# A change to a kernel

A Trainium2 kernel in Tile. Each change is traced through the code before it is run; then its result is given, and at the end why.

## The inputs

From the reference program:

~~~python
D_MODEL = 1024
BATCH = 1
SEQ = 256
DEPTH = 1
CHUNK = 64
MEM_LEN = 256
Q_BLOCK = 128
EPS = 1e-6
RET_HEADS = 4
RET_DK = D_MODEL // RET_HEADS
RET_DV = 2 * RET_DK
RET_THETA_BASE = 10000.0
DIFF_HEADS = 8
DIFF_DK = D_MODEL // (2 * DIFF_HEADS)
DIFF_DV = 2 * DIFF_DK
ROPE_THETA = 500000.0
ROT_DIM = DIFF_DK // 4
LAMBDA_INIT_SCALE = 0.1
MEM_HEADS = 4
MEM_DH = D_MODEL // MEM_HEADS
D_FF = 2816
N_BRANCHES = 3
RET_QK_W = RET_HEADS * RET_DK
RET_V_W = RET_HEADS * RET_DV
DIFF_QK_W = DIFF_HEADS * 2 * DIFF_DK
DIFF_V_W = DIFF_HEADS * DIFF_DV
MEM_Q_W = MEM_HEADS * MEM_DH
GATE_W = N_BRANCHES * D_MODEL
IN_SPLITS = (RET_QK_W, RET_QK_W, RET_V_W, RET_V_W, DIFF_QK_W, DIFF_QK_W, DIFF_V_W, MEM_Q_W, GATE_W)
D_IN = int(sum(IN_SPLITS))
IN_OFFSETS = tuple(int(o) for o in np.cumsum(IN_SPLITS)[:-1])
kernel_name = "hybrid_retention_diffattn_memory_macaron"
~~~

The reference program's inputs, by name, type and shape:

~~~text
x: float32 [1, 256, 1024]
mem: float32 [1, 256, 1024]
positions: int32 [1, 256]
ffn1_norm: float32 [1, 1024]
ffn1_w_gate: float32 [1, 1024, 2816]
ffn1_w_up: float32 [1, 1024, 2816]
ffn1_w_down: float32 [1, 2816, 1024]
mix_norm: float32 [1, 1024]
w_in: float32 [1, 1024, 13312]
b_gate: float32 [1, 3072]
ret_w_o: float32 [1, 2048, 1024]
diff_q_norm: float32 [1, 64]
diff_k_norm: float32 [1, 64]
diff_lambda_q1: float32 [1, 64]
diff_lambda_k1: float32 [1, 64]
diff_lambda_q2: float32 [1, 64]
diff_lambda_k2: float32 [1, 64]
diff_subln: float32 [1, 128]
diff_w_o: float32 [1, 1024, 1024]
mem_norm: float32 [1, 1024]
mem_w_kv: float32 [1, 1024, 2048]
mem_q_norm: float32 [1, 256]
mem_k_norm: float32 [1, 256]
mem_w_o: float32 [1, 1024, 1024]
w_out: float32 [1, 1024, 1024]
ffn2_norm: float32 [1, 1024]
ffn2_w_gate: float32 [1, 1024, 2816]
ffn2_w_up: float32 [1, 1024, 2816]
ffn2_w_down: float32 [1, 2816, 1024]
final_norm: float32 [1, 1024]
~~~

## The kernel

This version passes the check below.

~~~python
import math
from contextlib import ExitStack, nullcontext
import numpy as np
import concourse.bass as bass
import concourse.tile as tile
from concourse import mybir
from concourse.masks import make_identity
from concourse._compat import with_exitstack
F32 = mybir.dt.float32
F32R = mybir.dt.float32r
I32 = mybir.dt.int32
AF = mybir.ActivationFunctionType
ALU = mybir.AluOpType
AX = mybir.AxisListType.X
PSUM = bass.MemoryType.PSUM
P = 128
D = 1024
S = 256
NT = S // P
KT = D // P
FF = 2816
NPAIR = FF // 256
EPS = 1e-6
RH, RDK, RDV = 4, 256, 512
DH, DDK, DDV = 8, 64, 128
MH, MDH = 4, 256
ROT = 16
CHUNK = 64
LAM_INIT = 0.8 - 0.6 * math.exp(-0.0)
O_RQ, O_RK, O_RV, O_RG = 0, 1024, 2048, 4096
O_DQ, O_DK, O_DV, O_MQ, O_G = 6144, 7168, 8192, 9216, 10240
NEG = -1e30
LEAD = S + 1 + 512
WARM = 10
MAGIC = 12582912.0
TWO_PI = 2.0 * math.pi
def _pieces():
    out, rest = [], TWO_PI
    for step in (2.0 ** -8, 2.0 ** -19, 2.0 ** -30):
        c = math.floor(rest / step) * step
        out.append(c)
        rest -= c
    out.append(rest)
    return out
C1, C2, C3, C4 = _pieces()
@with_exitstack
def layer_kernel(ctx, tc, a):
    nc = tc.nc
    V, A, G, T = nc.vector, nc.scalar, nc.gpsimd, nc.tensor
    keep = tc.keep_in_program_order
    cp = ctx.enter_context(tc.tile_pool(name="cp", bufs=1))
    gp = ctx.enter_context(tc.tile_pool(name="gp", bufs=12))
    wp = ctx.enter_context(tc.tile_pool(name="wp", bufs=3))
    tp = ctx.enter_context(tc.tile_pool(name="tp", bufs=14))
    sp = ctx.enter_context(tc.tile_pool(name="sp", bufs=24))
    pp = ctx.enter_context(tc.tile_pool(name="pp", bufs=4, space=PSUM))
    cnt = [0]
    def nm(s):
        cnt[0] += 1
        return f"{s}_{cnt[0]}"
    def big(shape, dt=F32, n="g"):
        return gp.tile([P] + shape, dt, tag="g", name=nm(n))
    def mid(shape, dt=F32, n="t"):
        return tp.tile([P] + shape, dt, tag="t", name=nm(n))
    def small(n, nme="s"):
        return sp.tile([P, n], F32, tag="s", name=nm(nme))
    def const(shape, n, dt=F32):
        return cp.tile([P] + shape, dt, tag=n, name=n)
    def psj(shape):
        return pp.tile([P] + shape, F32, tag="pj", name=nm("pj"))
    def psa(shape):
        return pp.tile([P] + shape, F32, tag="at", name=nm("at"))
    lanes = []
    def tick():
        for lane in list(lanes):
            if next(lane, None) is None:
                lanes.remove(lane)
    def start(*gens):
        def chain():
            for g in gens:
                for _ in g:
                    yield 1
        lanes.append(chain())
    def finish():
        while lanes:
            tick()
    def wchunk(w, k0, kt, n0, n, deint=False, parts=1):
        shape = [kt, n]
        raw = wp.tile([P] + shape, F32, tag="raw", name=nm("raw"))
        hi = wp.tile([P] + shape, F32R, tag="hi", name=nm("hi"))
        lo = wp.tile([P] + shape, F32R, tag="lo", name=nm("lo"))
        src = w[k0 * P:(k0 + kt) * P, n0:n0 + n].rearrange("(k p) n -> p k n", p=P)
        step = kt // parts
        for q in range(parts):
            c = slice(q * step, (q + 1) * step)
            nc.sync.dma_start(raw[:, c, :], src[:, c, :])
        for q in range(parts):
            c = slice(q * step, (q + 1) * step)
            rv, hv, lv = raw[:, c, :], hi[:, c, :], lo[:, c, :]
            hb = hv.bitcast(F32)
            if deint:
                rv = rv.rearrange("p k (i e) -> p k e i", e=2)
                hv, lv, hb = (v.rearrange("p k (e i) -> p k e i", e=2) for v in (hv, lv, hb))
            A.copy(hv, rv)
            h = step // 2
            for e in (slice(0, h), slice(h, step)):
                V.tensor_sub(lv[:, e], rv[:, e], hb[:, e])
        return hi, lo
    class Pair:
        def __init__(self, n):
            self.t = [big([KT // 2, 2, S], F32R, n) for _ in range(2)]
        def both(self, k):
            return self.t[k // 4][:, k % 4, :, :]
        def part(self, i, k0, k1):
            return self.t[k0 // 4][:, k0 % 4:(k1 - 1) % 4 + 1, i, :]
        def hi(self, k0, k1):
            return self.part(0, k0, k1)
        def lo(self, k0, k1):
            return self.part(1, k0, k1)
        def h(self, k):
            return self.t[k // 4][:, k % 4, 0, :]
        def l(self, k):
            return self.t[k // 4][:, k % 4, 1, :]
    def mm_s(ps, w, xT, ks=(0, KT), first=True, last=True, turns=True):
        hi, lo = w
        k0, k1 = ks
        def upper(nt):
            for k in range(k0, k1):
                T.matmul(ps[nt], hi[:, k, nt * P:(nt + 1) * P], xT.both(k), start=(first and k == k0), stop=False,
                         skip_group_check=True)
        def lower(nt):
            for k in range(k0, k1):
                T.matmul(ps[nt][:, 0, :], lo[:, k, nt * P:(nt + 1) * P], xT.h(k), start=False,
                         stop=(last and k == k1 - 1), skip_group_check=True)
        for f, nt in ((upper, 0), (lower, 0), (upper, 1), (lower, 1)) if turns else (
                (upper, 0), (upper, 1), (lower, 0), (lower, 1)):
            f(nt)
    def joined(ps):
        o = mid([2, S], F32, "jo")
        for nt in range(2):
            A.copy(o[:, nt, :], ps[nt][:, 1, :])
            V.tensor_add(o[:, nt, :], ps[nt][:, 0, :], o[:, nt, :])
        return o
    def mm_b(ps, w, xT, t, k0, kt, first, last, c0=0, n=512):
        hi, lo = w
        tk = slice(t * P, (t + 1) * P)
        c = slice(c0, c0 + n)
        for k in range(kt):
            T.matmul(ps, xT.h(k0 + k)[:, tk], hi[:, k, c], start=(first and k == 0), stop=False)
            T.matmul(ps, xT.l(k0 + k)[:, tk], hi[:, k, c], start=False, stop=False)
        for k in range(kt):
            T.matmul(ps, xT.h(k0 + k)[:, tk], lo[:, k, c], start=False, stop=(last and k == kt - 1))
    def mm3(o, terms):
        n = 3 * len(terms)
        i = 0
        for ah, al, bh, bl in terms:
            for l, r in ((ah, bh), (ah, bl), (al, bh)):
                T.matmul(o, l, r, start=(i == 0), stop=(i == n - 1))
                i += 1
    def proj_b(w, n0, xT):
        ps = [psj([512]) for _ in range(NT)]
        for half in range(2):
            wc = wchunk(w, half * 4, 4, n0, 512)
            for t in range(NT):
                mm_b(ps[t], wc, xT, t, half * 4, 4, half == 0, half == 1)
            if half == 0:
                tick()
        return ps
    def proj_s(w, n0, xT, deint=False, alloc=None):
        ps = [(alloc or psj)([2, S]) for _ in range(2)]
        wc = wchunk(w, 0, KT, n0, 256, deint)
        mm_s(ps, wc, xT, turns=alloc is not None)
        return joined(ps)
    st = {}
    expo = const([8], "expo")
    def pow_rstd(ms, n, out=None):
        r = small(n, "rstd") if out is None else out
        G.tensor_tensor(r, ms, expo[:, :n], ALU.pow)
        return r
    def rstd_of(ss, n, count, out=None):
        ms = small(n, "ms")
        V.tensor_scalar(ms, ss, 1.0 / count, EPS, ALU.mult, ALU.add)
        return pow_rstd(ms, n, out)
    def rows_to_free(r, alloc):
        dg = mid([NT, P], F32, "dg")
        ps = alloc([S])
        for t in range(NT):
            st["dg"] = V.tensor_scalar_mul(dg[:, t, :], ident, r[:, t:t + 1]).ins
            keep(T.matmul(ps[:, t * P:(t + 1) * P], ones, dg[:, t, :], start=True, stop=True))
        rb = mid([S], F32, "rb")
        V.tensor_copy(rb, ps)
        return rb
    def split_gain(src, col, hi, lo):
        i = A.activation(hi, src, AF.Copy, scale=col)
        return i, V.scalar_tensor_tensor(lo, src, col, hi.bitcast(F32), ALU.mult, ALU.subtract)
    NCOL = a["cols"].shape[1]
    vcol = const([NCOL], "vcol")
    A.preload_act_table(AF.Silu)
    G_MQ, G_MK, G_SUB, G_DQ, G_MIX, G_MEM, G_F2 = 0, 2, 4, 5, 7, 15, 23
    def col(i):
        return vcol[:, i:i + 1]
    ident = const([P], "ident")
    ones = const([P], "ones")
    def transpose(out, in_):
        T.transpose(out, in_, ident)
    lead = [big([2, LEAD], F32, "lead") for _ in range(KT // 2)]
    lsrc = a["lead"].rearrange("p (k c) -> p k c", c=LEAD)
    cut = S + 1 + 256
    nc.sync.dma_start(lead[0][:, 0, 0:cut], lsrc[:, 0, 0:cut])
    nc.sync.dma_start(lead[0].rearrange("p k c -> p (k c)")[:, cut:], a["lead"][:, cut:2 * LEAD])
    for k in (2, 3):
        nc.sync.dma_start(lead[1][:, k - 2, :], lsrc[:, k, :])
    for q in (2, 3):
        nc.sync.dma_start(lead[q], lsrc[:, 2 * q:2 * q + 2, :])
    V.memset(ones, 1.0)
    V.memset(expo, -0.5)
    warm = psa([P])
    for i in range(WARM):
        T.matmul(warm, ones, ones, start=True, stop=True)
    make_identity(nc, ident)
    def split_rows(xr, g0):
        p = Pair("xp")
        for k in range(KT):
            split_gain(xr[:, k, :], col(g0 + k), p.h(k), p.l(k))
        return p
    class Hidden:
        def __init__(self, hi, lo):
            self.hi, self.lo = hi, lo
        def h(self, k):
            return self.hi[:, k, :]
        def l(self, k):
            return self.lo[:, k, :]
    def ffn(xT, w, rb, hooks, first, alloc, end=None):
        wg, wu, wd = w
        acc = []
        state = {}
        def hidden(sg, av):
            rv = state["rb"].unsqueeze(1).broadcast_to([P, 2, S])
            V.tensor_mul(sg, sg, rv)
            A.activation(sg, sg, AF.Silu)
            V.tensor_mul(av, av, sg)
            ah = mid([2, S], F32R, "ah")
            al = mid([2, S], F32R, "al")
            A.copy(ah, av)
            V.tensor_sub(al, av, ah.bitcast(F32))
            return Hidden(ah, al)
        def gate_up(j, alloc=None):
            return proj_s(wg, j * 256, xT, alloc=alloc), proj_s(wu, j * 256, xT, alloc=alloc)
        raw = [first, gate_up(1, alloc)]
        state["rb"] = rb()
        ready = [hidden(*p) for p in raw]
        for j in range(NPAIR):
            aT = ready.pop(0)
            if j in hooks:
                hooks[j]()
            if j == 0:
                with tc.issue_after(st["dg"]):
                    ready.append(hidden(*gate_up(j + 2)))
            elif j + 2 < NPAIR:
                ready.append(hidden(*gate_up(j + 2)))
            wc = wchunk(wd, 2 * j, 2, 0, D)
            if j == 0:
                acc = [[psa([512]) for _ in range(2)] for _ in range(NT)]
            if end and j == NPAIR - 2:
                held = wc, aT
                continue
            if end and j == NPAIR - 1:
                for t, c0, n in end:
                    ps = acc[t][c0 // 512][:, 0:n] if c0 % 512 == 0 else psj([n])
                    fresh = c0 % 512 != 0
                    mm_b(ps, *held, t, 0, 2, fresh, False, c0, n)
                    mm_b(ps, wc, aT, t, 0, 2, False, True, c0, n)
                acc.append(ps)
                continue
            for t in range(NT):
                for hf in range(2):
                    mm_b(acc[t][hf], wc, aT, t, 0, 2, j == 0, j == NPAIR - 1, hf * 512)
        return acc
    def resid(x, acc, t, hf, scale=0.5):
        c = slice(hf * 512, (hf + 1) * 512)
        return V.scalar_tensor_tensor(x[:, t, c], acc[t][hf], scale, x[:, t, c], ALU.mult, ALU.add)
    rows = const([288], "rows")
    gqk = const([2], "gqk")
    nlam = const([1], "nlam")
    cosT = const([2, S], "cosT")
    sinT = const([2, S], "sinT")
    dtab = const([NT, 2, 2, ROT], "dtab")
    rinv = const([1], "rinv")
    dinv = const([8], "dinv")
    dgain = rows[:, 0:32].rearrange("p (i d) -> p i d", d=ROT)
    lamr = rows[:, 32:288].rearrange("p (i d) -> p i d", d=DDK)
    def vcols():
        keep(G.dma_start(vcol, a["cols"]))
        keep(V.tensor_scalar_mul(col(G_SUB), col(G_SUB), 1.0 - LAM_INIT))
        keep(V.memset(vcol[0:ROT, G_DQ:G_DQ + 2], 1.0))
        keep(V.memset(vcol[64:64 + ROT, G_DQ:G_DQ + 2], 1.0))
        keep(V.tensor_mul(gqk, vcol[:, G_MQ:G_MQ + 2], vcol[:, G_MK:G_MK + 2]))
    def sincos(ang, n, cos_out, sin_out):
        n0 = mid([n], F32, "n0")
        n1 = mid([n], F32, "n1")
        n2 = mid([n], F32, "n2")
        def turns():
            V.tensor_scalar(n0, ang, 1.0 / TWO_PI, MAGIC, ALU.mult, ALU.add)
            V.tensor_scalar_sub(n0, n0, MAGIC)
        def take(*terms):
            for m, c in terms:
                V.scalar_tensor_tensor(ang, m, -c, ang, ALU.mult, ALU.add)
        turns()
        V.tensor_scalar_add(n2, n0, MAGIC * 2.0 ** 20)
        V.tensor_scalar_sub(n2, n2, MAGIC * 2.0 ** 20)
        V.tensor_sub(n0, n0, n2)
        V.tensor_scalar_add(n1, n0, MAGIC * 2.0 ** 12)
        V.tensor_scalar_sub(n1, n1, MAGIC * 2.0 ** 12)
        take((n2, C1), (n2, C2), (n1, C1), (n1, C2), (n2, C3))
        turns()
        take((n0, C1), (n0, C2), (n1, C3), (n2, C4), (n0, C3), (n1, C4), (n0, C4))
        turns()
        take((n0, C1), (n0, C2), (n0, C3 + C4))
        lim = 3.1415925
        V.tensor_scalar(ang, ang, lim, -lim, ALU.min, ALU.max)
        A.activation(sin_out, ang, AF.Sin)
        V.tensor_scalar_mul(n0, ang, -1.0)
        V.tensor_max(ang, ang, n0)
        V.tensor_scalar(ang, ang, -1.0, math.pi / 2, ALU.mult, ALU.add)
        A.activation(cos_out, ang, AF.Sin)
    def tables_ret():
        pi = mid([S], I32, "pi")
        keep(G.dma_start(pi, a["positions"].partition_broadcast(P)))
        keep(G.dma_start(rinv, a["c_rinv"]))
        keep(G.dma_start(dinv, a["c_dinv"].partition_broadcast(P)))
        keep(G.dma_start(rows[:, 0:288], a["rows"].partition_broadcast(P)))
        ang = mid([S], F32, "ang")
        V.tensor_copy(ang, pi)
        V.tensor_scalar_mul(ang, ang, rinv)
        sincos(ang, S, cosT[:, 0, :], sinT[:, 0, :])
        V.tensor_copy(cosT[:, 1, :], cosT[:, 0, :])
        V.tensor_scalar_mul(sinT[:, 1, :], sinT[:, 0, :], -1.0)
    def tables_diff():
        pc = small(2, "pc")
        pci = const([2], "pci", I32)
        keep(G.dma_start(pci, a["positions"].rearrange("(t p) -> p t", p=P)))
        V.tensor_copy(pc, pci)
        ang2 = small(16, "ang2")
        for t in range(NT):
            V.tensor_scalar_mul(ang2[:, t * 8:(t + 1) * 8], dinv, pc[:, t:t + 1])
        cs = small(16, "cs")
        sn = small(16, "sn")
        sincos(ang2, 16, cs, sn)
        for t in range(NT):
            for i in range(2):
                c8 = cs[:, t * 8:(t + 1) * 8]
                s8 = sn[:, t * 8:(t + 1) * 8]
                V.tensor_mul(dtab[:, t, i, 0, 0:8], c8, dgain[:, i, 0:8])
                V.tensor_mul(dtab[:, t, i, 0, 8:16], c8, dgain[:, i, 8:16])
                V.scalar_tensor_tensor(dtab[:, t, i, 1, 0:8], s8, -1.0, dgain[:, i, 8:16], ALU.mult, ALU.mult)
                V.tensor_mul(dtab[:, t, i, 1, 8:16], s8, dgain[:, i, 0:8])
    def lam():
        pr = mid([2, DDK], F32, "pr")
        V.tensor_mul(pr, lamr[:, 0:4:2, :], lamr[:, 1:4:2, :])
        sm = small(2, "sm")
        V.reduce_sum(sm, pr, axis=AX)
        A.activation(sm, sm, AF.Exp)
        V.tensor_sub(nlam, sm[:, 1:2], sm[:, 0:1])
        V.tensor_scalar_add(nlam, nlam, -LAM_INIT)
    x = big([NT, D], F32, "x")
    def first_ffn1():
        pg, pu = ([psa([2, S]) for _ in range(2)] for _ in range(2))
        xT = Pair("xp")
        w = [[wp.tile([P, KT // 2, 512], F32R, tag=n, name=nm(n)) for n in ("hi", "lo")] for _ in range(2)]
        def split_w(k, c):
            hi, lo = (v[:, k % 4, c] for v in w[k // 4])
            raw = lead[k // 2][:, k % 2, S + 1:][:, c]
            keep(A.copy(hi, raw))
            keep(V.tensor_sub(lo, raw, hi.bitcast(F32)))
        def mm(ps, k, c0):
            hi, lo = (v[:, k % 4, c0:c0 + 256] for v in w[k // 4])
            for nt in range(2):
                T.matmul(ps[nt], hi[:, nt * P:(nt + 1) * P], xT.both(k), start=(k == 0), stop=False,
                         skip_group_check=True)
            for nt in range(2):
                T.matmul(ps[nt][:, 0, :], lo[:, nt * P:(nt + 1) * P], xT.h(k), start=False, stop=(k == KT - 1),
                         skip_group_check=True)
        for k in range(KT):
            blk = lead[k // 2][:, k % 2, :]
            for i in split_gain(blk[:, 0:S], blk[:, S:S + 1], xT.h(k), xT.l(k)):
                keep(i)
            for c in ((slice(0, 256), slice(256, 512)) if k == 0 else (slice(0, 512),)):
                split_w(k, c)
            mm(pg, k, 0)
            mm(pu, k, 256)
        st["xT"] = xT
        return joined(pg), joined(pu)
    def stats1():
        xv = a["x"].rearrange("(t p) d -> p t d", p=P)
        for t in range(NT):
            nc.sync.dma_start(x[:, t, :], xv[:, t, :])
        return token_rstd(psa, "half1")
    def token_rstd(alloc, name, behind=None):
        ss = small(NT, "ss")
        j = big([NT, D], F32, "sq")
        with tc.issue_after(behind) if behind else nullcontext():
            for t in range(NT):
                A.activation(j[:, t, :], x[:, t, :], AF.Square, accum_out=ss[:, t:t + 1])
        r = rstd_of(ss, NT, D)
        rb = rows_to_free(r, alloc)
        st[name] = const([NT], name)
        V.tensor_scalar_mul(st[name], r, 0.5)
        return rb
    def mem_load():
        mt = big([KT, S], F32, "memT")
        nc.sync.dma_start(mt, a["memT"].rearrange("(k p) t -> p k t", p=P))
        m = big([NT, D], F32, "mem")
        nc.sync.dma_start(m, a["mem"].rearrange("(t p) d -> p t d", p=P))
        st["mem"], st["mt"] = m, mt
    def mem_norm():
        m = st["mem"]
        ss = small(NT, "ss")
        for t in range(NT):
            A.activation(m[:, t, :], m[:, t, :], AF.Square, accum_out=ss[:, t:t + 1])
        memr = const([NT], "memr")
        rstd_of(ss, NT, D, out=memr)
        memr2 = const([NT], "memr2")
        V.tensor_mul(memr2, memr, memr)
        st["memr"], st["memr2"] = memr, memr2
        st["memT"] = split_rows(st["mt"], G_MEM)
    hooks = {1: vcols, 2: tables_ret, 3: tables_diff, 5: mem_load, 7: mem_norm}
    w1s = (a["ffn1_w_gate"], a["ffn1_w_up"], a["ffn1_w_down"])
    pgu = first_ffn1()
    acc = ffn(st["xT"], w1s, stats1, hooks, pgu, psj)
    hT = Pair("hp")
    def mix_norm():
        xs = big([NT, D], F32, "xs")
        for t in range(NT):
            for hf in range(2):
                resid(x, acc, t, hf, st["half1"][:, t:t + 1])
            ss = small(1, "ss")
            A.activation(xs[:, t, :], x[:, t, :], AF.Square, accum_out=ss)
            r = rstd_of(ss, 1, D)
            V.tensor_scalar_mul(xs[:, t, :], x[:, t, :], r)
        lam()
        yield 1
        yield 1
        for q in range(4):
            ps = psa([2, S])
            for k in range(2):
                for t in range(NT):
                    transpose(ps[:, k, t * P:(t + 1) * P], xs[:, t, (2 * q + k) * P:(2 * q + k + 1) * P])
            for k in range(2):
                kk = 2 * q + k
                split_gain(ps[:, k, :], col(G_MIX + kk), hT.h(kk), hT.l(kk))
            if q == 1:
                yield 1
    start(mix_norm())
    tick()
    memT = st["memT"]
    w_in = a["w_in"]
    w_kv = a["mem_w_kv"]
    def group_stats(ps, ss, n, width):
        for i in range(n):
            j = mid([width], F32, "junk")
            A.activation(j, ps[:, i * width:(i + 1) * width], AF.Square, accum_out=ss[:, i:i + 1])
    mk = big([NT, D], F32, "mk")
    mkh = big([MH, 2, S], F32R, "mkh")
    mkl = big([MH, 2, S], F32R, "mkl")
    def mem_kT():
        yield 1
        yield 1
        for h in range(MH):
            ps = psa([2, S])
            for d in range(2):
                for t in range(NT):
                    transpose(ps[:, d, t * P:(t + 1) * P], mk[:, t, h * MDH + d * P:h * MDH + (d + 1) * P])
            for d in range(2):
                split_gain(ps[:, d, :], gqk[:, d:d + 1], mkh[:, h, d, :], mkl[:, h, d, :])
            yield 1
    for b in range(2):
        ps = proj_b(w_kv, b * 512, memT)
        for t in range(NT):
            ss = small(2, "ss")
            group_stats(ps[t], ss, 2, MDH)
            V.tensor_scalar_mul(ss, ss, st["memr2"][:, t:t + 1])
            r = rstd_of(ss, 2, MDH)
            V.tensor_scalar_mul(r, r, st["memr"][:, t:t + 1])
            for i in range(2):
                c = slice(b * 512 + i * MDH, b * 512 + (i + 1) * MDH)
                V.tensor_scalar_mul(mk[:, t, c], ps[t][:, i * MDH:(i + 1) * MDH], r[:, i:i + 1])
        tick()
    start(mem_kT())
    mvh = big([NT, D], F32R, "mvh")
    mvl = big([NT, D], F32R, "mvl")
    for b in range(2):
        ps = proj_b(w_kv, D + b * 512, memT)
        for t in range(NT):
            c = slice(b * 512, (b + 1) * 512)
            split_gain(ps[t], st["memr"][:, t:t + 1], mvh[:, t, c], mvl[:, t, c])
        tick()
    def diff_nat(off, which):
        nat = big([NT, D], F32, "dn")
        for b in range(2):
            ps = proj_b(w_in, off + b * 512, hT)
            for t in range(NT):
                sq = mid([512], F32, "sq")
                A.activation(sq, ps[t], AF.Square)
                ss = small(8, "ss")
                V.reduce_sum(ss, sq.rearrange("p (g d) -> p g d", d=DDK), axis=AX)
                r = rstd_of(ss, 8, DDK)
                V.tensor_mul(
                    nat[:, t, b * 512:(b + 1) * 512].rearrange("p (g d) -> p g d", d=DDK),
                    ps[t].rearrange("p (g d) -> p g d", d=DDK),
                    r.unsqueeze(2).broadcast_to([P, 8, DDK]),
                )
            tick()
        return nat
    def diff_T(nat, which, oT):
        for t in range(NT):
            v = nat[:, t, :].rearrange("p (g d) -> p g d", d=DDK)
            t1 = mid([16, ROT], F32, "r1")
            t2 = mid([16, ROT], F32, "r2")
            ca = dtab[:, t, which, 0, :].unsqueeze(1).broadcast_to([P, 16, ROT])
            sa = dtab[:, t, which, 1, 0:8].unsqueeze(1).broadcast_to([P, 16, 8])
            sb = dtab[:, t, which, 1, 8:16].unsqueeze(1).broadcast_to([P, 16, 8])
            V.tensor_mul(t1, v[:, :, 0:ROT], ca)
            V.tensor_mul(t2[:, :, 0:8], v[:, :, 8:16], sa)
            V.tensor_mul(t2[:, :, 8:16], v[:, :, 0:8], sb)
            V.tensor_add(v[:, :, 0:ROT], t1, t2)
        yield 1
        yield 1
        for h2 in range(DH // 2):
            ps = psa([2, S])
            for i in range(2):
                for t in range(NT):
                    transpose(ps[:, i, t * P:(t + 1) * P], nat[:, t, (2 * h2 + i) * P:(2 * h2 + i + 1) * P])
            V.tensor_scalar_mul(oT[:, 2 * h2:2 * h2 + 2, :], ps, col(G_DQ + which))
            if h2 == 1:
                yield 1
    dqn = diff_nat(O_DQ, 0)
    dqT = big([DH, S], F32, "dqT")
    start(diff_T(dqn, 0, dqT))
    dkn = diff_nat(O_DK, 1)
    dkT = big([DH, S], F32, "dkT")
    start(diff_T(dkn, 1, dkT))
    mqn = {}
    mss = const([NT * MH], "mss")
    mrq = const([NT * MH], "mrq")
    for b in range(2):
        ps = proj_b(w_in, O_MQ + b * 512, hT)
        for t in range(NT):
            group_stats(ps[t], mss[:, t * MH + 2 * b:t * MH + 2 * b + 2], 2, MDH)
            mqn[b, t] = mid([512], F32, "mq")
            V.tensor_copy(mqn[b, t], ps[t])
        tick()
    mo = Pair("mo")
    def mem_head(h):
        ps = psa([2, S])
        for d in range(2):
            for t in range(NT):
                c = (h % 2) * MDH + d * P
                transpose(ps[:, d, t * P:(t + 1) * P], mqn[h // 2, t][:, c:c + P])
        qh = mid([2, S], F32R, "qh")
        ql = mid([2, S], F32R, "ql")
        A.copy(qh, ps)
        V.tensor_sub(ql, ps, qh.bitcast(F32))
        yield 1
        ps = psa([NT, S])
        for t in range(NT):
            c = slice(t * P, (t + 1) * P)
            mm3(ps[:, t, :], [(qh[:, d, c], ql[:, d, c], mkh[:, h, d, :], mkl[:, h, d, :]) for d in range(2)])
        mx = small(2, "mx")
        V.reduce_max(mx, ps, axis=AX)
        nb = small(2, "nb")
        sums = small(2, "sums")
        e = mid([NT, S], F32, "e")
        for t in range(NT):
            sc = mrq[:, t * MH + h:t * MH + h + 1]
            V.scalar_tensor_tensor(nb[:, t:t + 1], mx[:, t:t + 1], -1.0, sc, ALU.mult, ALU.mult)
            A.activation(e[:, t, :], ps[:, t, :], AF.Exp, bias=nb[:, t:t + 1], scale=sc,
                         accum_out=sums[:, t:t + 1])
        rs = small(2, "rs")
        V.reciprocal(rs, sums)
        for t in range(NT):
            V.tensor_scalar_mul(e[:, t, :], e[:, t, :], rs[:, t:t + 1])
        yield 1
        pt = psa([2, S])
        for m in range(2):
            for t in range(NT):
                transpose(pt[:, m, t * P:(t + 1) * P], e[:, t, m * P:(m + 1) * P])
        eh = mid([2, S], F32R, "eh")
        el = mid([2, S], F32R, "el")
        A.copy(eh, pt)
        V.tensor_sub(el, pt, eh.bitcast(F32))
        yield 1
        po = psa([2, S])
        for d in range(2):
            c = slice(h * MDH + d * P, h * MDH + (d + 1) * P)
            mm3(po[:, d, :], [(mvh[:, m, c], mvl[:, m, c], eh[:, m, :], el[:, m, :]) for m in range(2)])
        hs = mo.hi(2 * h, 2 * h + 2)
        A.copy(hs, po)
        V.tensor_sub(mo.lo(2 * h, 2 * h + 2), po, hs.bitcast(F32))
    rstd_of(mss, NT * MH, MDH, out=mrq)
    V.tensor_scalar_mul(mrq, mrq, 1.0 / math.sqrt(MDH))
    def wait(n):
        for _ in range(n):
            yield 1
    for h in range(MH):
        start(wait(h), mem_head(h))
    dv = big([NT, D], F32, "dv")
    for b in range(2):
        ps = proj_b(w_in, O_DV + b * 512, hT)
        for t in range(NT):
            A.copy(dv[:, t, b * 512:(b + 1) * 512], ps[t])
        tick()
    do = Pair("do")
    def diff_pair(hp):
        heads = (2 * hp, 2 * hp + 1)
        sums = small(8, "sums")
        es = []
        for i, h in enumerate(heads):
            e = []
            s = [psa([3, P]) for _ in range(2)]
            def score(r, t):
                pr = slice(r * 64, (r + 1) * 64)
                keep(T.matmul(s[r][:, t:2 * t + 1, :], dqT[pr, h, t * P:(t + 1) * P], dkT[pr, h, 0:(t + 1) * P],
                              start=True, stop=True))
            score(1, 0)
            with tc.high_priority():
                score(0, 0)
                score(1, 1)
                score(0, 1)
            mx = small(6, "mx")
            for r in range(2):
                V.memset(s[r][0:64, 0:3:2, 64:128], NEG)
                V.reduce_max(mx[:, 3 * r:3 * r + 3], s[r], axis=AX)
            V.tensor_max(mx[:, 1:6:3], mx[:, 1:6:3], mx[:, 2:6:3])
            V.tensor_scalar_mul(mx, mx, -0.125)
            for r in range(2):
                w = mid([3, P], F32, "e")
                A.activation(w[:, 0, :], s[r][:, 0, :], AF.Exp, bias=mx[:, 3 * r:3 * r + 1], scale=0.125,
                             accum_out=sums[:, 2 * i + r:2 * i + r + 1])
                A.activation(w[:, 1:3, :], s[r][:, 1:3, :], AF.Exp, bias=mx[:, 3 * r + 1:3 * r + 2], scale=0.125,
                             accum_out=sums[:, 4 + 2 * i + r:5 + 2 * i + r])
                e.append(w)
            es.append(e)
            yield 1
        rs = small(8, "rs")
        V.reciprocal(rs, sums)
        cf = small(4, "cf")
        V.tensor_mul(cf, rs[:, 1:8:2], sums[:, 0:8:2])
        V.tensor_scalar_mul(cf, cf, nlam)
        for i in range(2):
            e, w = es[i]
            V.scalar_tensor_tensor(e[:, 0, :], w[:, 0, :], cf[:, i:i + 1], e[:, 0, :], ALU.mult, ALU.add)
            V.scalar_tensor_tensor(e[:, 1:3, :], w[:, 1:3, :], cf[:, 2 + i:3 + i], e[:, 1:3, :],
                                   ALU.mult, ALU.add)
        yield 1
        yield 1
        aT = []
        for i in range(2):
            e = es[i][0]
            pt = psa([3, P])
            for c in range(3):
                transpose(pt[:, c, :], e[:, c, :])
            at = mid([3, P], F32, "aT")
            A.copy(at, pt)
            aT.append(at)
        yield 1
        po = psa([2, 2, P])
        for i, h in enumerate(heads):
            c = slice(h * DDV, (h + 1) * DDV)
            T.matmul(po[:, 0, i, :], aT[i][:, 0, :], dv[:, 0, c], start=True, stop=True)
            T.matmul(po[:, 1, i, :], aT[i][:, 1, :], dv[:, 0, c], start=True, stop=False)
            T.matmul(po[:, 1, i, :], aT[i][:, 2, :], dv[:, 1, c], start=False, stop=True)
        pf = po.rearrange("p t i d -> p (t i) d")
        sq = mid([4, P], F32, "sq")
        A.activation(sq, pf, AF.Square)
        ss = small(4, "ss")
        V.reduce_sum(ss, sq, axis=AX)
        r0 = rs[:, 0:8:2]
        V.tensor_mul(ss, ss, r0)
        V.tensor_mul(ss, ss, r0)
        r = rstd_of(ss, 4, DDV)
        V.tensor_mul(r, r, r0)
        dn = mid([4, P], F32, "dn")
        V.tensor_mul(dn, pf, r.unsqueeze(2).broadcast_to([P, 4, P]))
        yield 1
        yield 1
        pt = psa([2, S])
        for i in range(2):
            for t in range(NT):
                transpose(pt[:, i, t * P:(t + 1) * P], dn[:, t * 2 + i, :])
        split_gain(pt, col(G_SUB), do.hi(2 * hp, 2 * hp + 2), do.lo(2 * hp, 2 * hp + 2))
    def gates(b):
        g = big([NT, D], F32, "tg")
        for n in range(2):
            c = slice(n * 512, (n + 1) * 512)
            bias = mid([512], F32, "bg")
            G.dma_start(bias, a["b_gate"][b * D + n * 512:b * D + (n + 1) * 512].partition_broadcast(P))
            ps = proj_b(w_in, O_G + b * D + n * 512, hT)
            for t in range(NT):
                V.tensor_add(g[:, t, c], ps[t], bias)
                A.activation(g[:, t, c], g[:, t, c], AF.Tanh, scale=0.5)
            tick()
        return g
    def merge(g, n, ps, m):
        c = slice(n * 512, (n + 1) * 512)
        for t in range(NT):
            gs = g[:, t, c]
            V.scalar_tensor_tensor(gs, gs, 1.0, ps[t], ALU.add, ALU.mult)
            if m is not None:
                V.tensor_add(m[:, t, c], m[:, t, c], gs)
    def branch(g, w, oT, m):
        for n in range(2):
            merge(g, n, proj_b(w, n * 512, oT), m)
            tick()
    start(wait(0), diff_pair(0), diff_pair(2))
    start(wait(5), diff_pair(1), diff_pair(3))
    m = gates(2)
    branch(m, a["mem_w_o"], mo, None)
    ro = [Pair("ro") for _ in range(2)]
    def ret_rope(o):
        t2 = mid([2, S], F32, "rt")
        V.tensor_mul(t2, o, sinT)
        V.tensor_mul(o, o, cosT)
        V.tensor_add(o[:, 0, :], o[:, 0, :], t2[:, 1, :])
        V.tensor_add(o[:, 1, :], o[:, 1, :], t2[:, 0, :])
        return o
    def ret_proj(h):
        dm = mid([3, P], F32, "dm")
        nc.sync.dma_start(dm, a["c_decay"][h].rearrange("p (c q) -> p c q", q=P))
        qT = ret_rope(proj_s(w_in, O_RQ + h * RDK, hT, True))
        tick()
        kT = ret_rope(proj_s(w_in, O_RK + h * RDK, hT, True))
        tick()
        pv = proj_b(w_in, O_RV + h * RDV, hT)
        rv = big([2, NT, RDV], F32R, "rv")
        for t in range(NT):
            A.copy(rv[:, 0, t, :], pv[t])
            V.tensor_sub(rv[:, 1, t, :], pv[t], rv[:, 0, t, :].bitcast(F32))
        tick()
        pg = proj_b(w_in, O_RG + h * RDV, hT)
        sg = []
        for t in range(NT):
            s = mid([RDV], F32, "sg")
            A.activation(s, pg[t], AF.Tanh, scale=0.5)
            V.scalar_tensor_tensor(s, s, 1.0, pg[t], ALU.add, ALU.mult)
            sg.append(s)
        tick()
        start(ret_attn(h, qT, kT, rv, sg, dm))
    def ret_attn(h, qT, kT, rv, sg, dm):
        ps = psa([3, P])
        pf = ps.rearrange("p c q -> p (c q)")
        for e in range(2):
            T.matmul(pf[:, 0:S], kT[:, e, 0:P], qT[:, e, :], start=(e == 0), stop=(e == 1))
        for e in range(2):
            T.matmul(ps[:, 2, :], kT[:, e, P:2 * P], qT[:, e, P:2 * P], start=(e == 0), stop=(e == 1))
        V.tensor_mul(dm, ps, dm)
        sh = mid([3, P], F32R, "sh")
        sl = mid([3, P], F32R, "sl")
        A.copy(sh, dm)
        V.tensor_sub(sl, dm, sh.bitcast(F32))
        yield 1
        ss = small(2, "ss")
        yield 1
        po = []
        for t in range(NT):
            p = psa([RDV])
            terms = ((0, 0),) if t == 0 else ((1, 0), (2, 1))
            mm3(p, [(sh[:, c, :], sl[:, c, :], rv[:, 0, k, :], rv[:, 1, k, :]) for c, k in terms])
            j = mid([RDV], F32, "junk")
            A.activation(j, p, AF.Square, accum_out=ss[:, t:t + 1])
            po.append(p)
        r = rstd_of(ss, 2, RDV)
        V.tensor_scalar_mul(r, r, 0.5)
        for t in range(NT):
            V.scalar_tensor_tensor(sg[t], po[t], r[:, t:t + 1], sg[t], ALU.mult, ALU.mult)
        yield 1
        yield 1
        o = ro[h // 2]
        f0 = (h % 2) * 4
        for t in range(NT):
            pt = psa([4, P])
            for f in range(4):
                transpose(pt[:, f, :], sg[t][:, f * P:(f + 1) * P])
            tk = slice(t * P, (t + 1) * P)
            hs = o.hi(f0, f0 + 4)[:, :, tk]
            A.copy(hs, pt)
            V.tensor_sub(o.lo(f0, f0 + 4)[:, :, tk], pt, hs.bitcast(F32))
    ret_proj(0)
    ret_proj(1)
    t1 = gates(1)
    branch(t1, a["diff_w_o"], do, m)
    ret_proj(2)
    ret_proj(3)
    t0 = gates(0)
    finish()
    mp = Pair("mp")
    def merged_T(n):
        for q in (2 * n, 2 * n + 1):
            ps = psj([2, S])
            for k in range(2):
                for t in range(NT):
                    transpose(ps[:, k, t * P:(t + 1) * P], m[:, t, (2 * q + k) * P:(2 * q + k + 1) * P])
            hs = mp.hi(2 * q, 2 * q + 2)
            A.copy(hs, ps)
            V.tensor_sub(mp.lo(2 * q, 2 * q + 2), ps, hs.bitcast(F32))
    for n in range(2):
        ps = [psj([512]) for _ in range(NT)]
        for q in range(4):
            wc = wchunk(a["ret_w_o"], q * 4, 4, n * 512, 512)
            for t in range(NT):
                mm_b(ps[t], wc, ro[q // 2], t, (q % 2) * 4, 4, q == 0, q == 3)
            if n == 1 and q == 1:
                merged_T(0)
        merge(t0, n, ps, m)
    acc = [[psa([512]) for _ in range(2)] for _ in range(NT)]
    xT = Pair("fp")
    def out_T(q):
        ps = psa([2, S])
        for k in range(2):
            for t in range(NT):
                transpose(ps[:, k, t * P:(t + 1) * P], x[:, t, (2 * q + k) * P:(2 * q + k + 1) * P])
        for k in range(2):
            kk = 2 * q + k
            st["fp"] = split_gain(ps[:, k, :], col(G_F2 + kk), xT.h(kk), xT.l(kk))[0].ins
    for half in range(2):
        for hf in range(2):
            wc = wchunk(a["w_out"], half * 4, 4, hf * 512, 512)
            for t in range(NT):
                mm_b(acc[t][hf], wc, mp, t, half * 4, 4, half == 0, half == 1)
                if half == 1 and hf == 1 and t == 0:
                    out_T(0)
                    out_T(1)
            if half == 0 and hf == 0:
                merged_T(1)
            if half == 1:
                for t in range(NT):
                    resid(x, acc, t, hf)
    def first_ffn2():
        pg, pu = ([psj([2, S]) for _ in range(2)] for _ in range(2))
        w0 = wchunk(a["ffn2_w_gate"], 0, KT, 0, 256, parts=2)
        w1 = wchunk(a["ffn2_w_up"], 0, KT, 0, 256, parts=2)
        mm_s(pg, w0, xT, (0, 4), last=False)
        mm_s(pu, w1, xT, (0, 4), last=False)
        out_T(2)
        out_T(3)
        mm_s(pg, w0, xT, (4, 8), first=False)
        jg = joined(pg)
        mm_s(pu, w1, xT, (4, 8), first=False)
        return jg, joined(pu)
    pgu = first_ffn2()
    gfin = big([D], F32, "gfin")
    G.dma_start(gfin, a["final_norm"].partition_broadcast(P))
    w2s = (a["ffn2_w_gate"], a["ffn2_w_up"], a["ffn2_w_down"])
    end = ((0, 0, 512), (0, 512, 512), (1, 0, 512), (1, 512, 256), (1, 768, 256))
    acc = ffn(xT, w2s, lambda: token_rstd(psj, "half2", st["fp"]), {}, pgu, psa, end)
    ov = a["out"].rearrange("(t p) d -> p t d", p=P)
    o = big([NT, D], F32, "o")
    def scaled(t, c0, c1, r):
        if t == 0 or c1 <= 512:
            keep(A.activation(o[:, t, c0:c1], o[:, t, c0:c1], AF.Copy, scale=r))
        else:
            keep(V.scalar_tensor_tensor(o[:, t, c0:c1], x[:, t, c0:c1], r, gfin[:, c0:c1], ALU.mult, ALU.mult))
    def added(ps, t, c0, c1):
        keep(V.scalar_tensor_tensor(x[:, t, c0:c1], ps, st["half2"][:, t:t + 1], x[:, t, c0:c1], ALU.mult, ALU.add))
    def squared(t, c0, c1, ss):
        keep(A.activation(mid([c1 - c0], F32, "junk"), x[:, t, c0:c1], AF.Square, accum_out=ss))
    def mean(ms, ss, fresh):
        if fresh:
            keep(V.tensor_scalar(ms, ss, 1.0 / D, EPS, ALU.mult, ALU.add))
        else:
            keep(V.scalar_tensor_tensor(ms, ss, 1.0 / D, ms, ALU.mult, ALU.add))
    def gained(t, c0, c1):
        keep(V.tensor_mul(o[:, t, c0:c1], x[:, t, c0:c1], gfin[:, c0:c1]))
    def block_first():
        ss, ms = small(2, "ss"), small(1, "ms")
        for hf in range(2):
            c0, c1 = hf * 512, hf * 512 + 512
            added(acc[0][hf], 0, c0, c1)
            squared(0, c0, c1, ss[:, hf:hf + 1])
            gained(0, c0, c1)
            mean(ms, ss[:, hf:hf + 1], hf == 0)
        r = pow_rstd(ms, 1)
        for c0, c1 in ((0, 512), (512, D)):
            scaled(0, c0, c1, r)
            nc.sync.dma_start(ov[:, 0, c0:c1], o[:, 0, c0:c1])
    def block_last():
        ss, ms = small(3, "ss"), small(1, "ms")
        added(acc[1][0], 1, 0, 512)
        squared(1, 0, 512, ss[:, 0:1])
        gained(1, 0, 512)
        added(acc[1][1], 1, 512, D)
        squared(1, 512, 768, ss[:, 1:2])
        mean(ms, ss[:, 0:1], True)
        added(acc[2], 1, 768, D)
        keep(V.scalar_tensor_tensor(mid([256], F32, "junk"), x[:, 1, 768:D], 1.0, x[:, 1, 768:D], ALU.mult, ALU.mult,
                                    accum_out=ss[:, 2:3]))
        mean(ms, ss[:, 1:2], False)
        mean(ms, ss[:, 2:3], False)
        r = pow_rstd(ms, 1)
        cuts = ((256, 512), (512, 768), (0, 256), (768, D))
        for c0, c1 in cuts:
            scaled(1, c0, c1, r)
        for eng, c0, c1 in ((nc.sync, 256, 768), (nc.scalar, 0, 256), (nc.sync, 768, D)):
            eng.dma_start(ov[:, 1, c0:c1], o[:, 1, c0:c1])
    block_first()
    block_last()
def _constants():
    f = np.float32
    lin = np.arange(RDK // 2, dtype=f) * (f(1) / f(RDK // 2 - 1))
    rinv = f(1) / np.power(10000.0, lin.astype(np.float64)).astype(f)
    dinv = f(1) / np.power(500000.0, np.arange(0, ROT, 2) / ROT).astype(f)
    i = np.arange(S)
    dec = np.zeros((RH, P, 3 * P), f)
    for h in range(RH):
        lg = np.float64(np.log(1.0 - 2.0 ** (-5.0 - h)).astype(f))
        full = np.exp(lg * np.abs(i[:, None] - i[None, :]))
        full = full * ((i[:, None] // CHUNK) <= (i[None, :] // CHUNK)) * RDK ** -0.5
        dec[h, :, 0:S] = full[0:P, :]
        dec[h, :, S:] = full[P:, P:]
    return {
        "c_rinv": rinv.reshape(P, 1).astype(f),
        "c_dinv": dinv.astype(f),
        "c_decay": dec,
    }
def _arrays(inputs):
    v = {n: np.ascontiguousarray(x)[0] for n, x in inputs.items()}
    def cols(n):
        return v[n].reshape(-1, P).T
    def twice(n):
        return np.concatenate([v[n], v[n]]).reshape(P, 1)
    out = {n: v[n] for n in v if v[n].ndim == 2}
    out["positions"] = v["positions"]
    out["final_norm"] = v["final_norm"]
    out["b_gate"] = v["b_gate"]
    lead = np.concatenate(
        [v["x"].T, v["ffn1_norm"].reshape(D, 1), v["ffn1_w_gate"][:, 0:256], v["ffn1_w_up"][:, 0:256]], axis=1)
    out["lead"] = lead.reshape(KT, P, LEAD).transpose(1, 0, 2).reshape(P, KT * LEAD)
    out["memT"] = v["mem"].T
    out["cols"] = np.concatenate(
        [cols("mem_q_norm"), cols("mem_k_norm"), cols("diff_subln"), twice("diff_q_norm"),
         twice("diff_k_norm"), cols("mix_norm"), cols("mem_norm"), cols("ffn2_norm")], axis=1)
    out["rows"] = np.concatenate(
        [v["diff_q_norm"][:ROT], v["diff_k_norm"][:ROT], v["diff_lambda_q1"], v["diff_lambda_k1"],
         v["diff_lambda_q2"], v["diff_lambda_k2"]])
    out.update(_constants())
    return {n: np.ascontiguousarray(x) for n, x in out.items()}
def kernel(**inputs):
    import concourse.bacc as bacc
    from concourse.bass_utils import run_bass_kernel_spmd
    nc = bacc.Bacc("TRN2", target_bir_lowering=False, num_devices=1)
    arrays, args = {}, {}
    for name, v in _arrays(inputs).items():
        arrays[f"in_{name}"] = v
        args[name] = nc.dram_tensor(f"in_{name}", v.shape, mybir.dt.from_np(v.dtype), kind="ExternalInput").ap()
    args["out"] = nc.dram_tensor("out_0", (S, D), F32, kind="ExternalOutput").ap()
    with tile.TileContext(nc) as tc:
        layer_kernel(tc, args)
    r = run_bass_kernel_spmd(nc, [arrays], core_ids=[0])
    return r.results[0]["out_0"].reshape(1, S, D)
~~~

## The check

Each version is built for the chip and then run in the instruction-level simulator with its race detector on. The run must end, and the outputs must be finite and agree with the reference within bounds. A version can fail by a data race, a semaphore race, a deadlock, NaN or inf, wrong values, a read of memory that it has not written, or a refusal by the build. The simulator fills memory that was never written with NaN and refuses most reads of bytes that still belong to an earlier tile. Tile gives a tile its slot at its first write; tiles of one tag take their slots in the order in which the code first writes them, while other ready work may be reordered; a deadlock over slots is found when the kernel is built.

## Change 1, to the kernel above

~~~diff
--- before.py
+++ after.py
@@ -614,18 +614,19 @@
         heads = (2 * hp, 2 * hp + 1)
         sums = small(8, "sums")
         es = []
+        s2 = [[psa([3, P]) for _ in range(2)] for _ in heads]
+        def score(i, r, t):
+            pr, h = slice(r * 64, (r + 1) * 64), heads[i]
+            keep(T.matmul(s2[i][r][:, t:2 * t + 1, :], dqT[pr, h, t * P:(t + 1) * P], dkT[pr, h, 0:(t + 1) * P],
+                          start=True, stop=True))
+        score(0, 0, 0)
+        with tc.high_priority():
+            score(0, 1, 0)
+            for i, t in ((1, 0), (0, 1), (1, 1)):
+                for r in (0, 1):
+                    score(i, r, t)
         for i, h in enumerate(heads):
-            e = []
-            s = [psa([3, P]) for _ in range(2)]
-            def score(r, t):
-                pr = slice(r * 64, (r + 1) * 64)
-                keep(T.matmul(s[r][:, t:2 * t + 1, :], dqT[pr, h, t * P:(t + 1) * P], dkT[pr, h, 0:(t + 1) * P],
-                              start=True, stop=True))
-            score(1, 0)
-            with tc.high_priority():
-                score(0, 0)
-                score(1, 1)
-                score(0, 1)
+            e, s = [], s2[i]
             mx = small(6, "mx")
             for r in range(2):
                 V.memset(s[r][0:64, 0:3:2, 64:128], NEG)
@@ -640,7 +641,8 @@
                              accum_out=sums[:, 4 + 2 * i + r:5 + 2 * i + r])
                 e.append(w)
             es.append(e)
-            yield 1
+        yield 1
+        yield 1
         rs = small(8, "rs")
         V.reciprocal(rs, sums)
         cf = small(4, "cf")
@@ -688,6 +690,7 @@
             for t in range(NT):
                 transpose(pt[:, i, t * P:(t + 1) * P], dn[:, t * 2 + i, :])
         split_gain(pt, col(G_SUB), do.hi(2 * hp, 2 * hp + 2), do.lo(2 * hp, 2 * hp + 2))
+        yield 1
     def gates(b):
         g = big([NT, D], F32, "tg")
         for n in range(2):
@@ -711,8 +714,8 @@
         for n in range(2):
             merge(g, n, proj_b(w, n * 512, oT), m)
             tick()
-    start(wait(0), diff_pair(0), diff_pair(2))
-    start(wait(5), diff_pair(1), diff_pair(3))
+    start(wait(4), diff_pair(0), diff_pair(2))
+    start(wait(7), diff_pair(1), diff_pair(3))
     m = gates(2)
     branch(m, a["mem_w_o"], mo, None)
     ro = [Pair("ro") for _ in range(2)]
~~~

### Trace

Step 1. The diff, hunk by hunk.
- Hunk 1: `diff_pair` now makes four `psa([3, P])` tiles at once (`s2`, tag "at", 4 buffers). It issues eight score matmuls in a new order before any softmax. `e, s = [], s2[i]` replaces the per-head allocation.
- Hunk 2: the `yield 1` at the end of each head's trip becomes two yields after the loop.
- Hunk 3: a `yield 1` is added after the final `split_gain` of `diff_pair`.
- Hunk 4: the lane delays go from 0 and 5 to 4 and 7. This moves every access that `diff_pair` makes of `dqT`, `dkT`, `dv` and `do`, and the lifetimes of tags "t", "s", "g" and "at".

Step 2. Names, shapes and coverage. `score(i, r, t)` takes `pr` = partitions 0-63 or 64-127 and `h = heads[i]`. The output is `s2[i][r][:, t:2*t+1, :]`: chunk 0 for t=0, chunks 1-2 for t=1. The right side is 128 or 256 columns, which matches. The calls are (0,0,0), (0,1,0), (1,0,0), (1,1,0), (0,0,1), (0,1,1), (1,0,1), (1,1,1), so all eight pieces are written once. Each tile is 384 fp32 = 1536 bytes, inside one bank. The softmax reads `s[r]` only after all eight in code order.

Step 3. Does `start=True` for t=1 damage chunk 0, or do row tiles meet in a bank? By the Trainium skill's PSUM page, the flag clears bits over the bank and not data. Chunk 0 was a complete single-matmul group, so nothing is added to it later. The same page says that different row tiles may not access one bank at the same time. `s2[i][r]` is written only from row half `r`, and four live tiles occupy four banks, so neighbouring r=0 and r=1 matmuls go to different banks. A reused slot is taken only after its former tile's readers.

Step 4. Do four simultaneous "at" tiles deadlock? `score(1,1,0)` needs the fourth slot. `keep` puts `score(0,0,1)` behind it, so `s2[0][0]` cannot be released first. All older "at" tiles must therefore be free without help from later code. `mem_head` reads each `ps`, `pt` and `po` before its next yield. `diff_pair` reads `pt`, `po` and the last `pt` before a yield. `ret_attn` reads `ps` by `V.tensor_mul(dm, ps, dm)`, and both `po` tiles before its yield. ffn1's `acc` ended in `mix_norm`, and the later `acc` comes after `finish()`. No "at" tile crosses a yield, so four slots become free. The first writes come in the order s2[0][0], s2[0][1], s2[1][0], s2[1][1]. The high-priority calls are kept behind the first one.

Step 5. Is `do` complete before `branch(t1, a["diff_w_o"], do, m)`? Yields per pair are now 2+2+1+2+1 = 8.
- Lane A: pair 0 scores at tick 5 and splits at tick 4+8=12. Pair 2 splits at tick 20.
- Lane B: pair 1 scores at tick 8 and splits at 15. Pair 3 scores at 16 and splits at 23.
- Ticks supplied: `gates(2)` 4, `branch` with `mem_w_o` 4 (8), `ret_proj(0)` 6 (14), `ret_proj(1)` 6 (20), `gates(1)` 4 (24).

In `ret_proj` the six are one after q, one after k, then one inside and one after each of two `proj_b`. The branch is reached after 24 ticks; the last write of `do` is in tick 23. The margin is one tick, and the added final yield does not move the split past it.

Step 6. Inputs of the delayed lanes. `dv`, `dqT` and `dkT` are written earlier still relative to use. `mo` depends on the memory lanes, whose ticks are unchanged: head 3 began with wait(3), 4 ticks pass during `dv`, and its last segment runs at tick 3. `branch(m, a["mem_w_o"], mo, None)` follows tick 4.

Step 7. Tag "t" has 14 slots. Does the new overlap with retention exceed them? A pair holds 4 `w` tiles after its scores, 2 after the combine (two ticks later), 2 `aT` two ticks after that, then 1 `dn`, then 0.
- Tick 9: lane A 2, lane B 4, `dm` and `qT` 2, then `kT` and `rt`: 10.
- Before tick 15: A 4 (pair 2), B 1, head 0's dm, q, k 3, `sg` 2, head 1's dm and q 2, `rt` 1: 13.
- Tick 15: A falls to 2, B to 0; `sh` and `sl` appear while dm, q and k of head 0 end. Live at most 11.
- Tick 16: A 2, B 4 (pair 3), sg 2, sh/sl 2, head 1's dm, q, k 3: 13.
- Tick 17: A's `aT` tiles replace its `e` tiles one by one, since each `e` is transposed before its `at` is written: still 2. Then in `ret_attn(0)`, t=0, `junk` is written while `sh` and `sl` are still needed for t=1: 2+4+2+2+3+1 = 14.

That is exactly 14.

Step 8. Recheck of that 14. The `mqn` tiles ended by tick 1, no gate bias is live inside `ret_proj`, and head 1's `sg` is written only after tick 19. For t=1 the matmuls have used `sh` and `sl` before its `junk`, so 12 live. Tick 18 reduces B to 2 and A to `sq` then `dn`. Tick 21 has B 1, head 1's dm, q, k, sg, sg, sh, sl, and a bias: 9. The peak equals `bufs=14` and does not exceed it.

Step 9. Tag "g", 12 slots. At tick 1 the live tiles are x, hT 2, mkh, mkl, mvh, mvl, dqT, dkT, dv, mo.t0 = 11. `mkh` and `mkl` end in that tick, then `tg` makes 10 and mo.t1 11 at tick 2. After tick 8: x, hT 2, dqT, dkT, dv, m = 7; rv and do.t0 bring 9 by tick 12. Around ticks 20-21: x, hT 2, dv, m, do 2, rv, ro.t0 and the new gate tile = 10. The longer life of `dqT` and `dkT` (to tick 16) fits.

Step 10. Tag "s", 24 slots. Each lane carries `sums`, later `rs`, across yields, plus short-lived `mx`, `cf`, `ss`, `ms`, `rstd`. Two diff lanes and one retention lane stay near ten at most.

Step 11. Could tags wait on each other in a circle? The earliest unissued instruction in code order finds only earlier tiles in its tag, and steps 4, 7, 9 and 10 show a slot for it. The `keep` edges follow code order too. No circle forms.

Step 12. Weighing. The arithmetic per head is unchanged; only order and timing move. The riskiest new accesses are the fourth score tile and the `junk` write at tick 17, which reaches 14 of 14. The first is closed by every "at" reader preceding its yield, the second by the count. The `do` read is closed by `gates(1)` ending at tick 24 against 23. The forecast is that the check passes, with remaining doubt in the exact slot fit.

Verdict before the run: it passes the check (chance of passing: 87 in 100).

### Result

The version passed the check. It also gave the right result on a Trainium2 chip.

## Why change 1 passed

A near version failed with a data race:

~~~text
PsumBankConflict: PSUM bank conflict (core 0): PE WRITE(at_490_3091) and the earlier PE WRITE(at_490_3091) both use PSUM bank 2, partitions 0-31, and nothing orders them: the earlier instruction is PE instruction #1745 and engine PE is only synchronized with PE instructions through #1732. PSUM collision: two Tensor Engine matmuls from different row tiles (stationary operands at SBUF partitions 0 and 64, tiling mode 64x128) write the same PSUM bank quadrant (partitions 0-127 and 0-127) without ordering. The PE array runs different row tiles of one tiling mode concurrently; on trn2 this is NRT error 1004 (PSUM_COLLISION) at 4 or more fp32 columns per matmul and silently wrong sums at 1-2 colum [cut]
~~~

From that version to this one (the hunks that bear on the fault; 2 others are left out):

~~~diff
--- before.py
+++ after.py
@@ -615,37 +615,29 @@
         sums = small(8, "sums")
         es = []
-        bank = [psa([4, P]) for _ in range(3)]
-        at0 = {(0, 1): (0, 0), (1, 1): (0, 1), (0, 0): (1, 0), (1, 0): (1, 1)}
-        at1 = {(0, 1): (0, 2), (0, 0): (2, 0), (1, 0): (1, 2), (1, 1): (2, 2)}
+        s2 = [[psa([3, P]) for _ in range(2)] for _ in heads]
         def score(i, r, t):
             pr, h = slice(r * 64, (r + 1) * 64), heads[i]
-            b, c = (at0, at1)[t][i, r]
-            keep(T.matmul(bank[b][:, c:c + t + 1, :], dqT[pr, h, t * P:(t + 1) * P], dkT[pr, h, 0:(t + 1) * P],
-                          start=True, stop=True, skip_group_check=True))
-        order = [(0, 0, 1), (0, 1, 1), (0, 0, 0), (0, 1, 0), (1, 0, 0), (1, 1, 0), (1, 0, 1), (1, 1, 1)]
-        score(*order[0])
+            keep(T.matmul(s2[i][r][:, t:2 * t + 1, :], dqT[pr, h, t * P:(t + 1) * P], dkT[pr, h, 0:(t + 1) * P],
+                          start=True, stop=True))
+        score(0, 0, 0)
         with tc.high_priority():
-            for c in order[1:]:
-                score(*c)
-        mx = small(12, "mx")
-        for b in range(3):
-            s = bank[b]
-            if b < 2:
-                V.memset(s[0:64, 0:2, 64:128], NEG)
-                V.memset(s[0:64, 3, 64:128], NEG)
-            else:
-                V.memset(s[0:64, 1:4:2, 64:128], NEG)
-            V.reduce_max(mx[:, 4 * b:4 * b + 4], s, axis=AX)
-        V.tensor_max(mx[:, 2:8:4], mx[:, 2:8:4], mx[:, 3:8:4])
-        V.tensor_max(mx[:, 8:12:2], mx[:, 8:12:2], mx[:, 9:12:2])
-        V.tensor_scalar_mul(mx, mx, -0.125)
-        for i in range(2):
-            e = []
+            score(0, 1, 0)
+            for i, t in ((1, 0), (0, 1), (1, 1)):
+                for r in (0, 1):
+                    score(i, r, t)
+        for i, h in enumerate(heads):
+            e, s = [], s2[i]
+            mx = small(6, "mx")
+            for r in range(2):
+                V.memset(s[r][0:64, 0:3:2, 64:128], NEG)
+                V.reduce_max(mx[:, 3 * r:3 * r + 3], s[r], axis=AX)
+            V.tensor_max(mx[:, 1:6:3], mx[:, 1:6:3], mx[:, 2:6:3])
+            V.tensor_scalar_mul(mx, mx, -0.125)
             for r in range(2):
                 w = mid([3, P], F32, "e")
-                for (b, c), d0, d1, k in ((at0[i, r], 0, 1, 0), (at1[i, r], 1, 3, 4)):
-                    j = 4 * b + c
-                    A.activation(w[:, d0:d1, :], bank[b][:, c:c + d1 - d0, :], AF.Exp, bias=mx[:, j:j + 1], scale=0.125,
-                                 accum_out=sums[:, k + 2 * i + r:k + 2 * i + r + 1])
+                A.activation(w[:, 0, :], s[r][:, 0, :], AF.Exp, bias=mx[:, 3 * r:3 * r + 1], scale=0.125,
+                             accum_out=sums[:, 2 * i + r:2 * i + r + 1])
+                A.activation(w[:, 1:3, :], s[r][:, 1:3, :], AF.Exp, bias=mx[:, 3 * r + 1:3 * r + 2], scale=0.125,
+                             accum_out=sums[:, 4 + 2 * i + r:5 + 2 * i + r])
                 e.append(w)
             es.append(e)
~~~

The change issues the scores of both heads, from both row halves, back to back. It could break most easily where TensorE writes from `r` = 0 and `r` = 1 share a PSUM bank. A skill page supplies the rule: different row tiles may not write one bank at the same time, and Tile gives two TensorE instructions queue order only. `keep` adds no wait that would close this.

`s2 = [[psa([3, P]) for _ in range(2)] for _ in heads]`, indexed `s2[i][r]`, gives each head and row half its own 1536-byte tile. A tile is therefore written from one row half only, and live tiles do not share a bank.

The near version packed three banks. `bank[0]` held only `r` = 1 and `bank[1]` only `r` = 0. `at1` put `(0, 0): (2, 0)` and `(1, 1): (2, 2)` into `bank[2]`, from stationary partitions 0 and 64. Those are `score(0, 0, 1)`, first in `order`, and `score(1, 1, 1)`, last. They touch disjoint columns, which does not help. The message names one tile, row tiles 0 and 64, and no wait between them. The pair is likely these two, since no other bank there mixes row halves.

The trace in hindsight. Step 3 decided the case: `s2[i][r]` "is written only from row half `r`". The recount agrees elsewhere: 8 yields per pair, the last `do` write in tick 23 of the 24 before the `diff_w_o` branch, and a peak of 14 tiles of tag "t" at tick 17.

Step 10's "near ten" is an estimate, not a sum. The pass settles the doubt in step 12 about slot fit, since the build found places for every tag. The chip run also gave the right result with these row tiles in separate banks.

To carry over. When score matmuls from different partition halves are regrouped into shared PSUM tiles, list the row half of every write per bank; disjoint columns and queue order do not make a mixed bank safe on trn2.
